# A change to a kernel

A Trainium2 kernel in Tile. Each change is traced through the code before it is run; then its result is given, and at the end why.

## The inputs

From the reference program:

~~~python
D_MODEL = 1024
BATCH = 1
SEQ = 1024
DEPTH = 1
D_CONV_BR = D_MODEL
CONV_A_WIDTH = 3
SSM_EXPAND = 2
D_SSM = SSM_EXPAND * D_MODEL
SSM_HEAD_DIM = 64
SSM_HEADS = D_SSM // SSM_HEAD_DIM
SSM_GROUPS = 4
HEADS_PER_GROUP = SSM_HEADS // SSM_GROUPS
SSM_STATE = 128
SSM_CONV_WIDTH = 4
SSM_CHUNK = 128
D_XBC = D_SSM + 2 * SSM_GROUPS * SSM_STATE
SPLIT_SIZES = (
    D_CONV_BR,
    D_CONV_BR,
    D_CONV_BR,
    D_CONV_BR,
    D_SSM,
    D_XBC,
    SSM_HEADS,
    D_MODEL,
    D_MODEL,
)
N_IN = sum(SPLIT_SIZES)
DEEPNORM_ALPHA = (2 * DEPTH) ** 0.25
DEEPNORM_BETA = (8 * DEPTH) ** -0.25
LN_EPS = 1e-5
RMS_EPS = 1e-5
DT_MIN = 1e-3
DT_MAX = 1e-1
A_INIT_MIN = 1.0
A_INIT_MAX = 16.0
kernel_name = "hybrid_shortconv_ssd_gated_merge_deepnorm"
_drawn_inputs = setup_inputs
def setup_inputs(seed: int = 0) -> dict:
    key = jax.random.key(seed)
    ks = jax.random.split(key, 20)
    f32 = jnp.float32
    nrm = lambda k, shape, s: jax.random.normal(k, shape, f32) * s
    x = jax.random.normal(ks[0], (BATCH, SEQ, D_MODEL), f32)
    ln_in_g = 1.0 + nrm(ks[1], (D_MODEL,), 0.02)
    ln_in_b = nrm(ks[2], (D_MODEL,), 0.02)
    w_in = nrm(ks[3], (DEPTH, D_MODEL, N_IN), D_MODEL ** -0.5)
    conv_a_w = nrm(ks[4], (DEPTH, CONV_A_WIDTH, D_CONV_BR), CONV_A_WIDTH ** -0.5)
    w_a_out = nrm(ks[5], (DEPTH, D_CONV_BR, D_MODEL), DEEPNORM_BETA * D_CONV_BR ** -0.5)
    conv_s_w = nrm(ks[6], (DEPTH, SSM_CONV_WIDTH, D_XBC), SSM_CONV_WIDTH ** -0.5)
    conv_s_b = nrm(ks[7], (DEPTH, D_XBC), 0.01)
    u = jax.random.uniform(ks[8], (DEPTH, SSM_HEADS), f32)
    dt0 = jnp.exp(u * (math.log(DT_MAX) - math.log(DT_MIN)) + math.log(DT_MIN))
    dt_bias = dt0 + jnp.log(-jnp.expm1(-dt0))
    a_log = jnp.log(jax.random.uniform(ks[9], (DEPTH, SSM_HEADS), f32, A_INIT_MIN, A_INIT_MAX))
    d_skip = 1.0 + nrm(ks[10], (DEPTH, SSM_HEADS), 0.1)
    norm_s_g = 1.0 + nrm(ks[11], (DEPTH, D_SSM), 0.02)
    w_s_out = nrm(ks[12], (DEPTH, D_SSM, D_MODEL), DEEPNORM_BETA * D_SSM ** -0.5)
    w_o = nrm(ks[13], (DEPTH, D_MODEL, D_MODEL), DEEPNORM_BETA * D_MODEL ** -0.5)
    ln_g = 1.0 + nrm(ks[14], (DEPTH, D_MODEL), 0.02)
    ln_b = nrm(ks[15], (DEPTH, D_MODEL), 0.02)
    return {"x": x, "ln_in_g": ln_in_g, "ln_in_b": ln_in_b, "w_in": w_in,
            "conv_a_w": conv_a_w, "w_a_out": w_a_out, "conv_s_w": conv_s_w, "conv_s_b": conv_s_b,
            "dt_bias": dt_bias, "a_log": a_log, "d_skip": d_skip, "norm_s_g": norm_s_g,
            "w_s_out": w_s_out, "w_o": w_o, "ln_g": ln_g, "ln_b": ln_b}
def setup_inputs(seed=0):
    import zlib
    import numpy as np
    out = dict(_drawn_inputs(seed))
    spreads = {}
    factors = {'conv_s_b': 8.0, 'd_skip': 4.519, 'norm_s_g': 8.0, 'ln_g': 2.878, 'ln_b': 2.865}
    for name, (base, spread) in spreads.items():
        noise = np.random.default_rng([zlib.crc32(name.encode()), seed]).standard_normal(out[name].shape)
        drawn = base * np.exp(spread * noise) if base else spread * noise
        out[name] = __import__('jax').numpy.asarray(drawn.astype(out[name].dtype))
    for name, factor in factors.items():
        out[name] = (out[name] * factor).astype(out[name].dtype)
    return out
~~~

## The kernel

This version passes the check below. Parts that the changes do not touch are left out, as marked.

~~~python
from contextlib import ExitStack
import concourse.bass as bass
import concourse.tile as tile
from concourse import mybir
from concourse._compat import with_exitstack
F32 = mybir.dt.float32
F32R = mybir.dt.float32r
AF = mybir.ActivationFunctionType
ALU = mybir.AluOpType
PSUM = bass.MemoryType.PSUM
P = 128
L = 1024
D = 1024
KT = D // P
HALF = 512
NCH = 8
H = 32
G = 4
HD = 64
HG = 4
ALPHA = 2.0 ** 0.25
EPS = 1e-5
T_U, T_B, T_C, T_ZA, T_ZS, T_X, T_BM, T_CM, T_GA, T_GS = 0, 8, 16, 24, 32, 48, 64, 68, 72, 80
C_CW, C_CB, C_CA, C_LG, C_LB, C_NG, C_D = 0, 96, 120, 144, 152, 160, 176
@with_exitstack
def trunk_kernel(ctx: ExitStack, tc: tile.TileContext, x, w_in, w_dt, w_a, w_s, w_o, par, con,
                 dt_bias, a_log, ln_in_g, ln_in_b, ln_g, ln_b, out):
    nc = tc.nc
    V, S, Gp, PE, SP = nc.vector, nc.scalar, nc.gpsimd, nc.tensor, nc.sync
    def dram(name, n):
        return [tc.dram_tile([P, L], F32, name=f"{name}{j}") for j in range(n)]
# ... lines 32 to 37 left out
    cst = ctx.enter_context(tc.tile_pool(name="cst", bufs=1))
    con_t = cst.tile([P, 512], F32, name="con_t")
    ident, upper, slow, ones = (con_t[:, i * P:(i + 1) * P] for i in range(4))
    par_t = cst.tile([P, 192], F32, name="par_t")
    def pc(col):
        return par_t[:, col:col + 1]
    eps_t = cst.tile([P, 1], F32, name="eps_t")
    V.memset(eps_t, EPS)
    mv_t = cst.tile([P, NCH, 2], F32, name="mv_t")
    rs_t = cst.tile([P, NCH], F32, name="rs_t")
    nb_t = cst.tile([P, NCH], F32, name="nb_t")
    dt_t = cst.tile([P, H, NCH], F32, name="dt_t")
    cum_t = cst.tile([P, H, NCH], F32, name="cum_t")
    dte_t = cst.tile([P, H, NCH], F32, name="dte_t")
    cdec_t = cst.tile([P, H, NCH], F32, name="cdec_t")
    def rsqrt(pool, r, v, n, tag):
        ve = pool.tile([P, n], F32, tag=tag + "a", name=tag + "a")
        q = pool.tile([P, n], F32, tag=tag + "b", name=tag + "b")
        S.activation(q, v, AF.Sqrt, bias=eps_t, scale=1.0)
        V.tensor_scalar(ve, v, EPS, -0.5, ALU.add, ALU.mult)
        V.reciprocal(r, q)
        if n == 1:
            V.scalar_tensor_tensor(q, r, ve, r, ALU.mult, ALU.mult)
        else:
            V.tensor_tensor(q, r, r, ALU.mult)
            V.tensor_tensor(q, q, ve, ALU.mult)
        V.scalar_tensor_tensor(r, q, 1.5, r, ALU.add, ALU.mult)
    def finish_stats(pool, st, mv, rs, nb, tag):
        V.bn_aggr(mv, st)
        rsqrt(pool, rs, mv[:, 1:2], 1, tag)
        V.scalar_tensor_tensor(nb, mv[:, 0:1], -1.0, rs, ALU.mult, ALU.mult)
    def sub_split(lo, full, hi, eng):
        return eng.tensor_tensor(lo, full, hi.bitcast(F32), ALU.subtract)
    def flat(t):
        return t.rearrange("p k f -> p (k f)")
    seen, behind = [None], {}
    def pin(keep):
        traced, new = nc.cur_bb.bb.instructions, []
        for ins in reversed(traced):
            if ins is seen[0]:
                break
            new.append(ins)
        seen[0] = traced[-1]
        for ins in reversed(new if keep else []):
            if ins.engine in behind:
                tc.add_manual_dep(ins, behind[ins.engine].name,
                                  mybir.DependencyInfo(mybir.DependencyClass.NoSync, mybir.DependencyReason.DATA),
                                  reason="pin")
            behind[ins.engine] = ins
    hp = tc.alloc_tile_pool(name="hp", bufs=1, side="right", reuse_waits="tile")
    ap = ctx.enter_context(tc.tile_pool(name="A", bufs=1, reuse_waits="tile"))
    pa = ctx.enter_context(tc.tile_pool(name="PA", bufs=1, space=PSUM, reuse_waits="tile"))
    est = tc.alloc_tile_pool(name="E", bufs=1, reuse_waits="tile")
    def unit(i, name):
        return hp.tile([P, 2, HALF], F32R, tag=f"q{i}", name=name)
    def full_unit(i, name):
        return hp.tile([P, L], F32, tag=f"q{i}", name=name)
    n_o = [0]
    def otile(name, i=None):
        if i is None:
            i = n_o[0] % 4
            n_o[0] += 1
        return ap.tile([P, L], F32, tag=f"O{i}", name=name)
    def cv(name):
        return ap.tile([P, L], F32, tag="cv", name=name, bufs=2)
    def rawt(name):
        return ap.tile([P, HALF], F32, tag="raw", name=name, bufs=8)
    def bank(tag, name):
        return pa.tile([P, HALF], F32, tag=tag, name=name, bufs={"U": 2, "yy": 2}.get(tag, 1))
    B = {}
    PLACE = {"t2": 0, "t1": 1, "t3": 2, "t4": 3}
    def b_unit(n, k):
        i = 4 * k + PLACE[n] if n in PLACE else 16 + 4 * ("b11", "b21", "b22").index(n) + k
        B[n, k] = unit(i, f"{n}_{k}")
        return B[n, k]
    POST = [16 + k for k in range(4)] + [20 + k for k in range(4)]
    POST += [4 * k + PLACE[n] for n in ("t2", "t1", "t3", "t4") for k in range(4)] + [24 + k for k in range(4)]
    PROD = {1: ("a11", "b11"), 2: ("a12", "b21"), 3: ("s4", "b22"), 4: ("a22", "t4"),
            5: ("s1", "t1"), 6: ("s2", "t2"), 7: ("s3", "t3")}
    def xp(i):
        return ("cv", T_X + 2 * i, T_X + 2 * i + 1)
    def zp(i):
        return ("zs", T_ZS + 2 * i, T_ZS + 2 * i + 1)
    conv_pairs = [(("uc", T_U + i, T_C + i), ("bz", T_B + i, T_ZA + i)) for i in range(KT)]
    gates = [("ga", T_GA + 2 * i, T_GA + 2 * i + 1) for i in range(4)]
    gates += [("gs", T_GS + 2 * i, T_GS + 2 * i + 1) for i in range(4)]
    EARLY = 3
    pairs = [zp(0), zp(1), gates[0], ("cv", T_BM, T_CM), xp(0), xp(1)]
    group_at = {0: len(pairs) - 1}
    for g in range(1, G):
        pairs += [("cv", T_BM + g, T_CM + g), *conv_pairs[2 * g - 2], xp(2 * g), zp(2 * g),
                  *(conv_pairs[2 * g - 1] if g < G - 1 else ()), xp(2 * g + 1), zp(2 * g + 1)]
        group_at[g] = len(pairs) - 1
    pairs += [gates[1], *conv_pairs[5], gates[2], *conv_pairs[6], gates[3], *conv_pairs[7], *gates[4:]]
    NP = len(pairs)
    assert NP == 44
    items = [("p", p, j) for j in (1, 2, 3, 6, 5, 7, 4) for p in range(EARLY)]
    late = None
    for p in range(EARLY, NP):
        items += [("p", p, 1)] + ([late] if late else []) + [("p", p, j) for j in (2, 6, 5, 7, 4)]
# ... lines 138 to 140 left out
    WAVE = 3
# ... lines 142 to 145 left out
    LA, LF = 3, 5
    START = 7 * EARLY
    raws, s1s, ops = {}, {}, {}
    def fetch_block(i, w):
        blocks = raws.setdefault(("p", i), {})
        k0 = (int(w[2]) - 1) * HALF
        blocks[w] = est.tile([P, HALF], F32, name=f"e{i}_{w}") if i < 2 else rawt(f"raw{i}_{w}")
        SP.dma_start(blocks[w], w_in[pairs[i][int(w[1])], :, k0:k0 + HALF])
    def fetch(n):
        if n >= len(items) or items[n][:2] in raws or items[n] in raws:
            return
        kind, i, j = items[n]
        if kind == "p":
            for w in ("a11", "a12", "a21", "a22"):
                fetch_block(i, w)
        else:
            r = rawt(f"raw_{kind}{i}_{j}")
            SP.dma_start(r, w_a[i, :, j * HALF:(j + 1) * HALF] if kind == "a" else
                         w_s[4 * i + j // 2, :, j % 2 * HALF:(j % 2 + 1) * HALF])
            raws[items[n]] = r
    def combine(p):
# ... lines 167 to 169 left out
        s1, s2 = (est.tile([P, HALF], F32, name=f"e{n}_{p}") if p < 2 and n == "s1" else
                  r["a11"] if p < 2 else ap.tile([P, HALF], F32, tag=n, name=f"{n}_{p}") for n in ("s1", "s2"))
        eng = V if p == 1 else Gp
        fs = [lambda: eng.tensor_tensor(s1, r["a21"], r["a22"], ALU.add),
              lambda: eng.tensor_tensor(s2, s1, r["a11"], ALU.subtract),
              lambda: eng.tensor_tensor(r["a21"], r["a11"], r["a21"], ALU.subtract)]
        if p < 2:
            fs = [fs[0], fs[2], fs[1]]
        for i, f in enumerate(fs):
            ins = q(eng, f) if p < EARLY else f()
            if p == 2 and i == 0:
                tc.add_manual_dep(ins.ins, b22_done[0].name,
                                  mybir.DependencyInfo(mybir.DependencyClass.Sync, mybir.DependencyReason.DATA), reason="later")
        s1s[p] = {"s1": s1, "s3": r["a21"], "s2": s2}
    def combine_last(p):
        if "s4" in s1s[p]:
            return
        a12 = raws["p", p]["a12"]
        eng = V if p < 2 else Gp
        f = lambda: eng.tensor_tensor(a12, a12, s1s[p]["s2"], ALU.subtract)
        q(eng, f) if p < EARLY else f()
        s1s[p]["s4"] = a12
    def source(n):
        kind, i, j = items[n]
        if kind != "p":
            return raws[items[n]]
        which = PROD[j][0]
        if which[0] == "s":
            combine(i)
            if which == "s4":
                combine_last(i)
            return s1s[i][which]
        return raws["p", i][which]
    his = {}
    def prep_hi(n, eng=None):
        if n >= len(items) or n in his:
            return
        fetch(n)
        src = source(n)
        kind, i, j = items[n]
        hi = his[n] = ap.tile([P, 4, P], F32R, tag="whi", name=f"whi{kind}{i}_{j}", bufs=LA + 1)
        if eng is None and 2 * EARLY <= n < START:
            q(S, lambda: S.activation(flat(hi), src, AF.Copy))
        elif eng is None:
            S.activation(flat(hi), src, AF.Copy)
        else:
            eng.tensor_copy(flat(hi), src)
    def prep_lo(n):
        if n >= len(items) or n in ops:
            return None
        kind, i, j = items[n]
        lo = ap.tile([P, 4, P], F32R, tag="wlo", name=f"wlo{kind}{i}_{j}", bufs=LA)
        ops[n] = his[n], lo
        return sub_split(flat(lo), source(n), flat(his[n]), V)
    def prep(n, eng=None):
        prep_hi(n, eng)
        return prep_lo(n)
# ... lines 227 to 230 left out
    def load_rows(s):
        xt = full_unit(s, f"x{s}")
        SP.dma_start(xt, x[s * P:(s + 1) * P, :])
        xs.append(xt)
# ... lines 235 to 255 left out
    wdt = est.tile([P, KT, 2 * H], F32R, name="wdt")
# ... lines 257 to 259 left out
    last = {}
    def q(eng, f):
        if eng in last:
            with tc.issue_after(last[eng].ins):
                ins = f()
        else:
            ins = f()
        last[eng] = ins
        return ins
    lst = {}
    def stats(s, i):
        if i == 0:
            lst[s] = cst.tile([P, 2, 6], F32, tag="lst", name=f"lst{s}", bufs=2)
        q(V, lambda: V.bn_stats(lst[s][:, i, :], xs[s][:, i * HALF:(i + 1) * HALF]))
        if i == 1:
            q(V, lambda: V.bn_aggr(mv_t[:, s, :], lst[s]))
    def factors(s, between=lambda: None):
        ss = slice(s, s + 2)
        ve, r0 = (cst.tile([P, 2], F32, tag=f"ln{i}", name=f"ln{i}_{s}") for i in range(2))
        r = rs_t[:, ss]
        q(S, lambda: S.activation(r0, mv_t[:, ss, 1], AF.Sqrt, bias=eps_t, scale=1.0))
        q(V, lambda: V.tensor_scalar(ve, mv_t[:, ss, 1], EPS, -0.5, ALU.add, ALU.mult))
        between()
        q(V, lambda: V.reciprocal(r, r0))
        q(V, lambda: V.tensor_tensor(r0, r, r, ALU.mult))
        q(V, lambda: V.tensor_tensor(r0, r0, ve, ALU.mult))
        q(V, lambda: V.scalar_tensor_tensor(r, r0, 1.5, r, ALU.add, ALU.mult))
        q(V, lambda: V.scalar_tensor_tensor(nb_t[:, ss], mv_t[:, ss, 0], -1.0, r, ALU.mult, ALU.mult))
    def norm(s, eng):
        xt, r, nb = xs[s], rs_t[:, s:s + 1], nb_t[:, s:s + 1]
        if eng is V:
            q(V, lambda: V.tensor_scalar(xt, xt, r, nb, ALU.mult, ALU.add))
        else:
            q(S, lambda: S.activation(xt, xt, AF.Identity, bias=nb, scale=r))
    hf = [{}, {}]
    def evac(hf_i, k, ps):
        if k % 4 not in hf[hf_i]:
            hf[hf_i][k % 4] = full_unit(8 + 2 * (k % 4) + hf_i, f"hf{hf_i}{k % 4}")
        full = hf[hf_i][k % 4][:, k // 4 * HALF:(k // 4 + 1) * HALF]
        q(S, lambda: S.activation(full, ps, AF.Identity, bias=pc(C_LB + k), scale=pc(C_LG + k)))
        name = {(0, 0): "b11", (0, 1): "b21", (1, 1): "b22"}.get((hf_i, k // 4))
        if name:
            u = b_unit(name, k % 4)
            q(V, lambda: V.tensor_copy(u[:, 0, :], full))
            q(V, lambda: sub_split(u[:, 1, :], full, u[:, 0, :], V))
    for s in (0, 1):
        stats(s, 0)
        stats(s, 1)
    trs = [bank(t, f"tr0{i}") for i, t in enumerate(("U", "cx", "yy", "yy", "U", "c4", "tr", "st"))]
    factors(0, lambda: stats(2, 0))
    norm(0, S)
# ... lines 311 to 316 left out
    norm(2, S)
    Gp.tensor_copy(wdt[:, :, 0:H], wdt_raw)
    Gp.tensor_tensor(wdt[:, :, H:], wdt_raw, wdt[:, :, 0:H].bitcast(F32), ALU.subtract)
    with tc.issue_after(last[V].ins):
        last[V] = prep(0, V)
    combine(0)
    for s in (0, 1, 3, 2):
        for k in range(KT):
            q(PE, lambda: PE.transpose(trs[k][:, s % 4 * P:(s % 4 + 1) * P], xs[s][:, k * P:(k + 1) * P], ident))
        for i in range(4 if s == 1 else 0):
            q(PE, lambda: PE.matmul(trs[7][:, 256:HALF], lhsT=warm[:, :P], rhs=warm[:, :256], start=True, stop=True))
    for k in range(KT):
        evac(0, k, trs[k])
# ... lines 330 to 343 left out
    def second_half(ks, tags):
        trs = {k: bank(t, f"tr1{k}") for k, t in zip(ks, tags)}
        for k in ks:
            for s in (4, 5, 7, 6):
                q(PE, lambda: PE.transpose(trs[k][:, s % 4 * P:(s % 4 + 1) * P], xs[s][:, k * P:(k + 1) * P], ident))
        for k in ks:
            evac(1, k, trs[k])
    def lower_quarter():
        combine_last(0)
        prep_hi(2 * EARLY)
        combine(1)
        q(V, lambda: prep_lo(2 * EARLY))
        second_half((4, 5, 6, 7), ("c4", "tr", "st", "cx"))
        b22_done.append(last[V].ins)
        combine_last(1)
        prep_hi(2 * EARLY + 1)
        q(V, lambda: prep_lo(2 * EARLY + 1))
    def upper_quarter():
        second_half((0, 1, 2, 3), ("cx", "st", "cx", "st"))
        prep_hi(2 * EARLY + 2)
    def quarter_sums():
        for k in range(4):
            b11, b21 = hf[0][k][:, :HALF], hf[0][k][:, HALF:]
            b12, b22 = hf[1][k][:, :HALF], hf[1][k][:, HALF:]
            tt = cv(f"t12_{k}"), cv(f"t34_{k}")
            t = {"t1": tt[0][:, :HALF], "t2": tt[0][:, HALF:], "t3": tt[1][:, :HALF], "t4": tt[1][:, HALF:]}
            V.tensor_tensor(t["t1"], b12, b11, ALU.subtract)
            V.tensor_tensor(t["t2"], b22, t["t1"], ALU.subtract)
            V.tensor_tensor(t["t3"], b22, b12, ALU.subtract)
            V.tensor_tensor(t["t4"], b21, t["t2"], ALU.subtract)
            for n in ("t2", "t1", "t3", "t4"):
                u = b_unit(n, k)
                S.activation(u[:, 0, :], t[n], AF.Copy)
                sub_split(u[:, 1, :], t[n], u[:, 0, :], V)
    def dt_project(hf_i):
        dps = bank("c4", f"dps{hf_i}")
        steps = [(k, "b11") for k in range(4)] + ([(k, "t1") for k in range(4)] if hf_i else [])
        steps += [(k, "b22" if hf_i else "b21") for k in range(4, KT)]
        for i, (k, n) in enumerate(steps):
            u = B[n, k % 4]
            PE.matmul(dps[:2 * H, :], lhsT=wdt[:, k, :], rhs=u[:, 0, :], start=(i == 0), stop=False)
            PE.matmul(dps[:2 * H, :], lhsT=wdt[:, k, :], rhs=u[:, 1, :], start=False, stop=(i == len(steps) - 1))
        S.activation(dT[hf_i][:2 * H, :], dps[:2 * H, :], AF.Copy)
    w4 = []
    def dt_turn():
        trd = bank("tr", "trd")
        trd3 = trd.rearrange("p (c h) -> p c h", c=NCH)
        for c in range(NCH):
            PE.transpose(trd3[:, c, :], dT[c // 4][:2 * H, c % 4 * P:(c % 4 + 1) * P], ident[:2 * H, :2 * H])
        w4.append(cv("w4").rearrange("p (i h c) -> p i h c", i=4, h=H))
        v = w4[0][:, 0]
        S.activation(v, trd3[:, :, 0:H].rearrange("p c h -> p h c"), AF.Copy)
        V.tensor_tensor(v, v, trd3[:, :, H:].rearrange("p c h -> p h c"), ALU.add)
        V.tensor_tensor(v, v, db_t.unsqueeze(2).to_broadcast([P, H, NCH]), ALU.add)
    def dt_steps():
# ... lines 399 to 401 left out
        S.activation(e, v, AF.Abs)
        S.activation(e, e, AF.Exp, bias=0.0, scale=-1.0)
        S.activation(al_t, al_t, AF.Exp)
        yield
        V.tensor_scalar(s1, e, 2.0, None, ALU.add)
        V.reciprocal(s2, s1)
        V.tensor_tensor(s1, e, s2, ALU.mult)
# ... lines 409 to 411 left out
        for i, d in enumerate((13, 11, 9, 7, 5, 3, 1)):
            V.tensor_tensor(e, e, s2, ALU.mult)
            V.tensor_scalar(e, e, 2.0 / d, None, ALU.add)
            if i % 2:
                yield
        V.tensor_tensor(e, e, s1, ALU.mult)
        V.tensor_scalar(v, v, 0.0, None, ALU.max)
        V.tensor_tensor(dt_t, v, e, ALU.add)
        V.scalar_tensor_tensor(s1, dt_t, -1.0, al_t.unsqueeze(2).to_broadcast([P, H, NCH]), ALU.mult, ALU.mult)
        yield
        yield
        pc1, pc2 = bank("tr", "pc1"), bank("st", "pc2")
        PE.matmul(pc1[:, 0:256], lhsT=upper, rhs=s1f, start=True, stop=True)
        PE.matmul(pc1[:, 256:512], lhsT=slow, rhs=s1f, start=True, stop=True)
# ... lines 426 to 430 left out
        for i in range(2):
            PE.transpose(pc2[:, 256 + i * P:256 + (i + 1) * P], cumf[:, i * P:(i + 1) * P], ident)
        ce = cv("ceT")
        cT, eT = (ce[:, i * 256:(i + 1) * 256].rearrange("p (i l) -> p i l", i=2) for i in range(2))
        V.tensor_copy(cT.rearrange("p i l -> p (i l)"), pc2[:, 256:512])
        S.activation(eT.rearrange("p i l -> p (i l)"), pc2[:, 256:512], AF.Exp)
        yield
        for i in range(2):
            rows = slice(i * 16, (i + 1) * 16)
            SP.dma_start(cum_d[rows, :].rearrange("h (c l) -> (h c) l", c=NCH), cT[:, i, :])
            SP.dma_start(ecum_d[rows, :].rearrange("h (c l) -> (h c) l", c=NCH), eT[:, i, :])
        yield
    kept, taken = {}, set()
    def take(p, o1, o2):
        kind, ta, tb = pairs[p]
        if kind == "uc":
            i = ta - T_U
            def scale():
                kept[i] = cv(f"acc{i}")
                S.activation(kept[i], o1, AF.Copy, scale=pc(C_CA + 3 * i + 2))
            def conv():
                acc = kept[i]
                for d in (1, 2):
                    V.scalar_tensor_tensor(acc[:, d:], o1[:, :L - d], pc(C_CA + 3 * i + 2 - d), acc[:, d:], ALU.mult, ALU.add)
# ... lines 455 to 457 left out
            def first():
                V.tensor_tensor(o1, o1, kept.pop(i), ALU.mult)
                S.activation(o2, o2, AF.Silu)
            steps = [first, lambda: V.tensor_tensor(o2, o2, o1, ALU.mult), lambda: SP.dma_start(ya_d[i], o2)]
        elif kind == "cv":
            o = {}
            def bias(t, r):
                j = t - T_X
                o[t] = cv(f"cv{t}")
                S.activation(o[t], r, AF.Identity, bias=pc(C_CB + j), scale=pc(C_CW + 4 * j + 3))
            def tap(t, r, d):
                c = C_CW + 4 * (t - T_X) + 3 - d
                V.scalar_tensor_tensor(o[t][:, d:], r[:, :L - d], pc(c), o[t][:, d:], ALU.mult, ALU.add)
            def close(t):
                j = t - T_X
                S.activation(o[t], o[t], AF.Silu)
                S.dma_start(xg_d[j // 4][:, j % 4, :] if j < 16 else bc_d[(j - 16) % 4][:, (j - 16) // 4, :], o[t])
            steps = [lambda: bias(ta, o1), lambda: (tap(ta, o1, 1), bias(tb, o2)), lambda: tap(ta, o1, 2),
                     lambda: tap(ta, o1, 3), lambda: (tap(tb, o2, 1), close(ta)), lambda: tap(tb, o2, 2),
                     lambda: tap(tb, o2, 3), lambda: close(tb)]
        else:
            def gate(t, r):
                S.activation(r, r, AF.Silu if kind == "zs" else AF.Sigmoid)
                S.dma_start({"zs": lambda: zs_d[(t - T_ZS) // 4][:, (t - T_ZS) % 4, :], "ga": lambda: sga_d[t - T_GA],
                             "gs": lambda: sgs_d[t - T_GS]}[kind](), r)
# ... lines 483 to 487 left out
        else:
            for d, f in enumerate(steps):
                later.setdefault(now[0] + d, []).append(f)
    later, now = {}, [0]
    sd = {}
    XT, ZS, BC, EM, YT, XD, XW, CB, BS, ST = ({} for _ in range(10))
    def srows(g, c):
        return slice(c * P, (c + 1) * P)
    def s_load(n):
        g, c = divmod(n, NCH)
        cs = srows(g, c)
        for i in range(2):
            EM[n, i] = sd["p"].tile([P, HG, P], F32, tag="em", name=f"em{n}_{i}", bufs=4)
            h0 = 8 * g + 4 * i
            SP.dma_start(EM[n, i], cum_d[h0:h0 + HG, cs].partition_broadcast(P))
        BC[n] = sd["p"].tile([P, 2, P], F32, tag="bc", name=f"bc{n}", bufs=2)
        SP.dma_start(BC[n], bc_d[g][:, :, cs])
    def s_load_x(n):
        g, c = divmod(n, NCH)
        XT[n] = sd["p"].tile([P, 4, P], F32, tag="x", name=f"xT{n}", bufs=2)
        SP.dma_start(XT[n], xg_d[g][:, :, srows(g, c)])
    def s_load_y(n):
        g, c = divmod(n, NCH)
        YT[n] = sd["p"].tile([P, 4, P], F32, tag="y", name=f"y{n}", bufs=2)
        if c > 0:
            for i in range(2):
                src = ecum_d[8 * g:8 * g + 8, srows(g, c)].rearrange("(t i) l -> i t l", i=2)[i]
                SP.dma_start(YT[n][i * HD:(i + 1) * HD], src.partition_broadcast(HD))
    def s_load_z(n):
        g, c = divmod(n, NCH)
        ZS[n] = sd["p"].tile([P, 4, P], F32, tag="z", name=f"z{n}", bufs=1)
        SP.dma_start(ZS[n], zs_d[g][:, :, srows(g, c)])
    def s_decay(n, i):
        g, c = divmod(n, NCH)
        em = EM[n, i]
        for h in range(HG):
            S.activation(em[:, h, :], em[:, h, :], AF.Relu, bias=cum_t[:, 8 * g + 4 * i + h, c:c + 1], scale=-1.0)
        for j in range(2 if i else 0):
            S.activation(EM[n, j], EM[n, j], AF.Exp, bias=0.0, scale=-1.0)
    def s_turn(n, i):
        g, c = divmod(n, NCH)
        ps = bank("tr", f"tr{n}_{i}")
        for t in range(2):
            PE.transpose(ps[:, t * P:(t + 1) * P], XT[n][:, 2 * i + t, :], ident)
        hs = slice(8 * g + 4 * i, 8 * g + 4 * i + HG)
        if i == 0:
            if c < NCH - 1:
                PE.transpose(ps[:, 256:384], BC[n][:, 0, :], ident)
            PE.matmul(ps[:, 384:512], lhsT=BC[n][:, 0, :], rhs=BC[n][:, 1, :], start=True, stop=True)
            CB[n] = sd["p"].tile([P, P], F32, tag="cb", name=f"cb{n}", bufs=1)
            V.tensor_tensor(CB[n], ps[:, 384:512], upper, ALU.mult)
            if c < NCH - 1:
                BS[n] = sd["p"].tile([P, P], F32, tag="bs", name=f"bs{n}", bufs=2)
                S.activation(BS[n], ps[:, 256:384], AF.Copy)
        xd = sd["p"].tile([P, HG, HD], F32, tag="xd", name=f"xd{n}_{i}", bufs=2)
        V.tensor_tensor(xd, ps[:, 0:256].rearrange("p (h d) -> p h d", h=HG),
                        dt_t[:, hs, c].unsqueeze(2).to_broadcast([P, HG, HD]), ALU.mult)
        XD[n, i] = xd
    def s_mask(n):
        for i in range(2):
            V.tensor_tensor(EM[n, i], EM[n, i], CB[n].unsqueeze(1).to_broadcast([P, HG, P]), ALU.mult)
    def s_weigh(n):
        g, c = divmod(n, NCH)
        for i in range(2 if c < NCH - 1 else 0):
            hs = slice(8 * g + 4 * i, 8 * g + 4 * i + HG)
            xw = XW[n, i] = sd["p"].tile([P, HG, HD], F32, tag="xw", name=f"xw{n}_{i}", bufs=2)
            Gp.tensor_tensor(xw, XD[n, i], dte_t[:, hs, c].unsqueeze(2).to_broadcast([P, HG, HD]), ALU.mult)
    YA, YB, NS_ = {}, {}, {}
    def s_main(n):
        g, c = divmod(n, NCH)
        YA[n] = bank("yy", f"ya{n}")
        if c > 0:
            YB[n] = bank("yy", f"yb{n}")
            for t in range(4):
                PE.matmul(YB[n][:, t * P:(t + 1) * P], lhsT=ST[g][:, t * P:(t + 1) * P], rhs=BC[n][:, 1, :],
# ... lines 563 to 568 left out
        if c < NCH - 1:
            st = bank("st", f"st{n}")
            for i in range(2):
                PE.matmul(st[:, i * 256:(i + 1) * 256], lhsT=BS[n], rhs=XW[n, i].rearrange("p h d -> p (h d)"),
                          start=True, stop=True)
            if c == 0:
                ST[g] = sd["p"].tile([P, HALF], F32, tag="S", name=f"S{g}", bufs=1)
                S.activation(ST[g], st, AF.Copy)
            else:
                s3 = ST[g].rearrange("p (h d) -> p h d", h=8)
                Gp.tensor_tensor(s3, s3, cdec_t[:, 8 * g:8 * g + 8, c].unsqueeze(2).to_broadcast([P, 8, HD]), ALU.mult)
                NS_[n] = st
    def s_state(n):
        if n in NS_:
            g = n // NCH
            V.tensor_tensor(ST[g], NS_[n], ST[g], ALU.add)
    def s_rows(n):
        g, c = divmod(n, NCH)
        y = YT[n].rearrange("p t l -> p (t l)")
        if c > 0:
            V.tensor_tensor(y, YB[n], y, ALU.mult)
            V.tensor_tensor(y, YA[n], y, ALU.add)
        else:
            S.activation(y, YA[n], AF.Copy)
    def s_gate(n):
        g, c = divmod(n, NCH)
        y = YT[n]
        for t in range(4):
            V.scalar_tensor_tensor(y[:, t, :], XT[n][:, t, :], pc(C_D + 4 * g + t), y[:, t, :], ALU.mult, ALU.add)
    def s_gate_z(n):
        V.tensor_tensor(YT[n], YT[n], ZS[n], ALU.mult)
    def s_square(n):
        S.activation(ZS[n], YT[n], AF.Square)
    def s_fold(n):
        z = ZS[n]
        Gp.tensor_tensor(z[:, 0:2, :], z[:, 0:2, :], z[:, 2:4, :], ALU.add)
        Gp.tensor_tensor(z[:, 0, :], z[:, 0, :], z[:, 1, :], ALU.add)
    def s_store(n):
        g, c = divmod(n, NCH)
        SP.dma_start(gat_d[g][:, :, srows(g, c)], YT[n])
    MS, RR = {}, {}
    def s_sum(n):
        g, c = divmod(n, NCH)
        if c == 0:
            MS[g] = cst.tile([P, NCH], F32, tag="ms", name=f"ms{g}")
        ps = bank("tr", f"trs{n}")
        PE.matmul(ps[:, 256:257], lhsT=ZS[n][:, 0, :], rhs=ones[:, 0:1], start=True, stop=True)
        S.activation(MS[g][:, c:c + 1], ps[:, 256:257], AF.Copy, scale=1.0 / 512.0)
        if c == NCH - 1:
            RR[g] = cst.tile([P, NCH], F32, tag="rr", name=f"rr{g}")
            rsqrt(cst, RR[g], MS[g], NCH, "rq")
    def s_root(n):
        g, c = divmod(n, NCH)
        if c == NCH - 1:
            ps = bank("tr", f"trr{g}")
            PE.transpose(ps[:NCH, 256:384], RR[g], ident)
            row = sd["p"].tile([NCH, P], F32, tag="row", name=f"row{g}", bufs=1)
            S.activation(row, ps[:NCH, 256:384], AF.Copy)
            SP.dma_start(rst_d[g].squeeze(0).rearrange("(c p) -> c p", p=P), row)
    NS = G * NCH
    micro = []
    def stage(*fs):
        fs = [f for f in fs if f[1] < NS]
        if fs:
            micro.append((max(f[1] for f in fs) // NCH, fs))
    stage((s_load, 0), (s_load_x, 0))
    stage((s_load, 1), (s_load_x, 1), (s_load_y, 0))
# ... lines 636 to 640 left out
    for n in range(NS):
# ... lines 642 to 647 left out
        stage((s_sum, n), (s_store, n))
    stage((lambda n: None, NS - 1))
    stage((s_root, NS - 1))
    def start_post():
        sd["p"].release()
        xp_ = sd["x"] = tc.alloc_tile_pool(name="X", bufs=1, reuse_waits="tile")
        for k in range(KT):
            r = xtile(k % 7, f"ya{k}")
            SP.dma_start(r, ya_d[k])
            ya_raw[k] = r
    def turn_ya(k):
        halves("a", k, ya_raw[k], (2 * k, 2 * k + 1), eng=Gp)
    def xtile(i, name, dt=F32, shape=(P, L)):
        return sd["x"].tile(list(shape), dt, tag=f"x{i}", name=name)
    ya_raw, Y, sga, M, WO, sy = {}, {}, {}, {}, {}, {}
    def post_unit(i, name):
        return unit(POST[i], name) if i < 28 else xtile(i - 28, name, F32R, (P, 2, HALF))
    def halves(s, k, src, places, rest_later=False, eng=None):
        parts = [src[:, hf_i * HALF:(hf_i + 1) * HALF] for hf_i in range(2)]
        us = [post_unit(i, f"{s}_{k}{hf_i}") for hf_i, i in enumerate(places)]
        for hf_i in range(2):
            Y[s, k, hf_i] = us[hf_i]
            S.activation(us[hf_i][:, 0, :], parts[hf_i], AF.Copy)
        def rests():
            for u, part, e in zip(us, parts, (V, eng or V)):
                sub_split(u[:, 1, :], part, u[:, 0, :], e)
        if rest_later:
            later.setdefault(now[0] + 1, []).append(rests)
        else:
            rests()
    YP = list(range(16, 32)) + list(range(16))
    GT = [("x", 4), ("x", 5), ("x", 6), ("o", 2), ("o", 3)]
    rb_t = {}
    def place(where, name):
        kind, i = where
        return xtile(i, name) if kind == "x" else otile(name, i) if kind == "o" else cv(name)
    def prep_y(t):
        g, k = divmod(t, 4)
        if k == 0:
            rb_t[g] = cv(f"rb{g}")
            SP.dma_start(rb_t[g], rst_d[g].squeeze(0).partition_broadcast(P))
        rb = rb_t[g]
        y = place(GT[t % 5], f"gt{t}")
        SP.dma_start(y, gat_d[g][:, k, :])
        def work():
            V.scalar_tensor_tensor(y, y, pc(C_NG + t), rb, ALU.mult, ALU.mult)
            halves("y", t, y, YP[2 * t:2 * t + 2], True)
        later.setdefault(now[0] + 1, []).append(work)
    n_bank = [0]
    def pbank(name):
        n_bank[0] += 1
        return bank(("U", "cx", "yy", "tr", "U", "c4", "yy", "st")[n_bank[0] % 8], name)
    def mm3(ps, hi, lo, k, u, start, stop):
        PE.matmul(ps, lhsT=hi[:, k, :], rhs=u[:, 0, :], start=start, stop=False)
        PE.matmul(ps, lhsT=hi[:, k, :], rhs=u[:, 1, :], start=False, stop=False)
        PE.matmul(ps, lhsT=lo[:, k, :], rhs=u[:, 0, :], start=False, stop=stop)
    hcols = (slice(0, HALF), slice(HALF, L))
    abank = {}
    a0, s0 = item_at["a", 0, 0], item_at["s", 0, 0]
# ... lines 707 to 709 left out
    SG = [("x", 5), ("x", 6), ("x", 4), ("c", 0), ("c", 0), ("o", 2), ("o", 3), ("o", 1)]
    gy_at = {s0 + 5: 0, s0 + 7: 1, s0 + 9: 2}
    for j in range(WAVE, KT):
        gy_at[item_at["s", 1 if j == KT - 1 else 0, j]] = j
    def item_a(j, kh, hi, lo):
        if kh == 0:
            sga[j] = otile(f"sga{j}", j % 2)
            SP.dma_start(sga[j], sga_d[j])
        for hf_i in range(2):
            if kh == 0:
                abank[hf_i] = pbank(f"p_wa{j}_{hf_i}")
            for k in range(4):
                mm3(abank[hf_i], hi, lo, k, Y["a", 4 * kh + k, hf_i], kh == 0 and k == 0, kh == 1 and k == 3)
        if kh == 1:
            banks = dict(abank)
            def gate():
                for hf_i in range(2):
                    V.tensor_tensor(sga[j][:, hcols[hf_i]], banks[hf_i], sga[j][:, hcols[hf_i]], ALU.mult)
            sums.setdefault(now[0] + 1, []).append(gate)
            later.setdefault(now[0] + 2, []).append(lambda: SP.dma_start(yag_d[j], sga[j]))
    gy = {}
    def load_gy(j):
        M[j] = place(SG[j], f"sg{j}")
        SP.dma_start(M[j], sgs_d[j])
        gy[j] = otile(f"yg{j}", j % 2 if j < KT - 1 else 0)
        SP.dma_start(gy[j], yag_d[j])
    def split_m(j, hf_i, u):
        part = M[j][:, hcols[hf_i]]
        M[j, hf_i] = u
        S.activation(u[:, 0, :], part, AF.Copy)
        sub_split(u[:, 1, :], part, u[:, 0, :], V)
    raw_wo = {}
    def load_wo(k, hf_i):
        raw_wo[k, hf_i] = rawt(f"raw_wo{k}_{hf_i}")
        SP.dma_start(raw_wo[k, hf_i], w_o[k, :, hcols[hf_i]])
    def split_wo(k, hf_i, u, eng=None):
        WO[k, hf_i] = u
        r = raw_wo.pop((k, hf_i))
        S.activation(u[:, 0, :], r, AF.Copy)
        sub_split(u[:, 1, :], r, u[:, 0, :], eng or V)
    norm_t, res = {}, {}
    def load_norm(n, where, src):
        t = norm_t[n] = post_unit_f(*where, n)
        SP.dma_start(t, src.partition_broadcast(P))
    def post_unit_f(kind, i, name):
        return full_unit(POST[i], name) if kind == "q" else place((kind, i), name)
    RES = [("q", 2), ("q", 3), ("o", 0), ("o", 3), ("o", 1)]
    def load_res(s):
        r = res[s] = post_unit_f(*RES[s % 5], f"res{s}")
        SP.dma_start(r, x[s * P:(s + 1) * P, :])
    def residual(s):
        r = res[s]
        S.activation(r, r, AF.Identity, bias=nb_t[:, s:s + 1], scale=rs_t[:, s:s + 1])
        Gp.tensor_tensor(r, r, norm_t["ag"], ALU.mult)
        Gp.tensor_tensor(r, r, norm_t["ab"], ALU.add)
    def item_s(g, j, hi, lo):
        if g == 0:
            sy[j] = [pbank(f"p_ws{j}_{i}") for i in range(2)]
        ps = sy[j]
        for hf_i in range(2):
            for k in range(4):
                mm3(ps[hf_i], hi, lo, k, Y["y", 4 * g + k, hf_i], g == 0 and k == 0, g == G - 1 and k == 3)
        def evac():
            for hf_i in range(2):
                sl = hcols[hf_i]
                V.tensor_tensor(M[j][:, sl], ps[hf_i], M[j][:, sl], ALU.mult)
                V.tensor_tensor(M[j][:, sl], M[j][:, sl], gy[j][:, sl], ALU.add)
                if j == KT - 1:
                    split_m(j, hf_i, post_unit(31 if hf_i == 0 else 15, f"m{j}_{hf_i}"))
        if g == G - 1:
            if j == KT - 1:
                evac()
            else:
                sums.setdefault(now[0] + 1, []).append(evac)
        if j == KT - 1:
            if g < 2:
                for k in range(4 * g, 4 * g + 4):
                    load_wo(k, 0)
            else:
                for k in range(4 * (g - 2), 4 * (g - 2) + 4):
                    load_wo(k, 1)
            if g == 1:
                for k in range(4):
                    split_m(k, 0, post_unit(16 + k, f"m{k}_0"))
                    split_wo(k, 0, post_unit(20 + k, f"wo{k}_0"))
            if g == 2:
                for k in range(4):
                    if k < 3:
                        split_m(4 + k, 0, post_unit(24 + k, f"m{4 + k}_0"))
                    split_wo(4 + k, 0, post_unit(27 + k, f"wo{4 + k}_0"))
            if g == 3:
                for n, i, src in (("ag", 0, ln_in_g), ("ab", 1, ln_in_b)):
                    load_norm(n, ("q", i), src)
                for t in range(2):
                    load_res(t)
                for k in range(4):
                    split_wo(k, 1, post_unit(4 + k, f"wo{k}_1"))
    U, C4, O = {}, {}, {}
    EBANK = {(0, 1): "U", (1, 1): "yy", (2, 1): "yy", (0, 2): "cx", (1, 2): "U", (2, 2): "cx",
             (0, 3): "c4", (1, 3): "tr", (2, 3): "st", (0, 5): "cx", (1, 5): "tr", (2, 5): "st",
             (0, 4): "cx", (1, 4): "tr", (2, 4): "st"}
    def item_p(p, j, hi, lo):
        early = p < EARLY
        if j == 1:
            U[p] = bank(EBANK[p, 1] if early else "U", f"pU{p}")
            O[p] = [otile(f"oa{p}") if p != 2 else est.tile([P, L], F32, name="oa2"), None]
        if O[p][1] is None and (j == 7 or early and j == 5):
            O[p][1] = otile(f"ob{p}") if p != 2 else est.tile([P, L], F32, name="ob2")
        if j in (1, 6, 7):
            ps = U[p]
        elif early:
            ps = bank(EBANK[p, j], f"p{j}_{p}")
        elif j in (5, 3):
            if j == 5:
                C4[p] = bank("c4", f"p4_{p}")
            ps = C4[p]
        else:
            ps = bank("cx", f"p{j}_{p}")
        bn = PROD[j][1]
        for k in range(4):
# ... lines 830 to 839 left out
        def add(out, psum, more):
            f = lambda: V.tensor_tensor(out, psum, more, ALU.add)
            if early:
                f()
            else:
                sums.setdefault(now[0] + 1, []).append(f)
# ... lines 846 to 878 left out
    for n, (kind, i, j) in enumerate(items):
# ... lines 880 to 891 left out
        else:
            prep_hi(n + LA)
            prep_lo(n + LA - 1)
        hi, lo = ops.pop(n)
        ops[n] = None
        if kind == "p":
            item_p(i, j, hi, lo)
            if n == 2 * EARLY - 1:
                dt_project(0)
# ... lines 901 to 908 left out
            if n == START - 1:
                est.release()
                sd["p"] = tc.alloc_tile_pool(name="S", bufs=1, reuse_waits="tile")
        elif kind == "a":
            item_a(i, j, hi, lo)
            if i == 0 and j == 0:
                turn_ya(6)
                turn_ya(7)
        else:
            item_s(i, j, hi, lo)
        for t in y_at.get(n, ()):
            prep_y(t)
        if n in gy_at:
            load_gy(gy_at[n])
        if n == START - 1:
            dt_work = dt_steps()
        if n >= START and dt_work is not None and n != first_cv:
            if next(dt_work, "done") == "done":
                dt_work = None
        for f in sums.pop(n, ()):
            f()
        for f in later.pop(n, ()):
            f()
        if kind == "p" and n >= START:
            if micro:
                if group_at[micro[0][0]] in taken:
                    for f, *a in micro.pop(0)[1]:
                        f(*a)
                if not micro:
                    start_post()
            if i == NP - 1 and j in (2, 6, 5, 7, 4, 3):
                assert not micro
                turn_ya((2, 6, 5, 7, 4, 3).index(j))
        pin(n >= START)
    for n in norm_t.values():
        S.activation(n, n, AF.Copy, scale=ALPHA)
    residual(0)
    for k in range(4, KT):
        split_wo(k, 1, post_unit(4 + k, f"wo{k}_1"))
    residual(1)
    load_res(2)
    for k, i in enumerate((12, 13, 14, 33, 34, 32)):
        split_m(k, 1, post_unit(i, f"m{k}_1"))
    split_m(6, 1, ap.tile([P, 2, HALF], F32R, tag="cv", name="m6_1", bufs=2))
    load_norm("lg", ("c", 0), ln_g)
    load_norm("lb", ("o", 2), ln_b)
    residual(2)
    lg, lb = norm_t["lg"], norm_t["lb"]
    st = {}
    def project(s, i, lo, n):
        sl = slice(lo, lo + n)
        ps = pbank(f"p_wo{s}_{i}")[:, :n]
        for k in range(KT):
            mh, ml = (M[k, s // 4][:, v, s % 4 * P:(s % 4 + 1) * P] for v in range(2))
            w = WO[k, lo // HALF]
            cols = slice(lo % HALF, lo % HALF + n)
            PE.matmul(ps, lhsT=mh, rhs=w[:, 0, cols], start=(k == 0), stop=False)
            PE.matmul(ps, lhsT=mh, rhs=w[:, 1, cols], start=False, stop=False)
            PE.matmul(ps, lhsT=ml, rhs=w[:, 0, cols], start=False, stop=(k == KT - 1))
        V.tensor_tensor(res[s][:, sl], ps, res[s][:, sl], ALU.add)
        V.bn_stats(st[s][:, i, :], res[s][:, sl])
    def norm_out(s, n):
        last_row = s == NCH - 1
        r = res[s]
        mv = cst.tile([P, 2], F32, tag="mv", name=f"mv{s}", bufs=2)
        rs, nb = (cst.tile([P, 1], F32, tag="w" + n_, name=f"{n_}{s}", bufs=2) for n_ in ("rs", "nb"))
        finish_stats(cst, st[s][:, :n, :], mv, rs, nb, "lo")
        cut = 832 if last_row else 0
        if last_row:
            V.scalar_tensor_tensor(r[:, :cut], r[:, :cut], mv[:, 0:1], lg[:, :cut], ALU.subtract, ALU.mult)
            V.scalar_tensor_tensor(r[:, :cut], r[:, :cut], rs, lb[:, :cut], ALU.mult, ALU.add)
            S.dma_start(out[s * P:(s + 1) * P, :cut], r[:, :cut])
        sl = slice(cut, D)
        S.activation(r[:, sl], r[:, sl], AF.Identity, bias=nb, scale=rs)
        Gp.tensor_tensor(r[:, sl], r[:, sl], lg[:, sl], ALU.mult)
        Gp.tensor_tensor(r[:, sl], r[:, sl], lb[:, sl], ALU.add)
        SP.dma_start(out[s * P:(s + 1) * P, sl], r[:, sl])
    for s in range(NCH):
        if s != 1:
            st[s] = cst.tile([P, 3, 6], F32, tag="st", name=f"st{s}", bufs=2)
        if s == 0:
            st[1] = cst.tile([P, 3, 6], F32, tag="st", name="st1", bufs=2)
            for i in range(2):
                for t in range(2):
                    project(t, i, i * HALF, HALF)
        elif s == NCH - 1:
            for i, (lo, n) in enumerate(((0, 512), (512, 256), (768, 256))):
                project(s, i, lo, n)
        elif s > 1:
            for i in range(2):
                project(s, i, i * HALF, HALF)
        if s + 3 < NCH:
            load_res(s + 3)
        norm_out(s, 3 if s == NCH - 1 else 2)
        if s + 3 < NCH:
            residual(s + 3)
        pin(True)
    sd["x"].release()
# ... lines 1007 to 1012 left out
    def tiles(m):
        k, n = m.shape
        return m.reshape(k // P, P, n // P, P).transpose(2, 1, 0, 3).reshape(n // P, P, k)
    def cols(m):
        return m.reshape(-1, P).T
# ... lines 1018 to 1040 left out
def kernel(**inputs):
    import numpy as _np
    import concourse.bacc as _bacc
    import concourse.tile as _tile
    from concourse import mybir as _mybir
    from concourse.bass_utils import run_bass_kernel_spmd as _run
    nc = _bacc.Bacc("TRN2", target_bir_lowering=False, num_devices=1)
    arrays, args = {}, []
    for name, a in _layout(inputs).items():
        a = _np.ascontiguousarray(a)
        arrays[f"in_{name}_dram"] = a
        args.append(nc.dram_tensor(f"in_{name}_dram", a.shape, _mybir.dt.from_np(a.dtype), kind="ExternalInput").ap())
    args.append(nc.dram_tensor("out_0_dram", (L, D), F32, kind="ExternalOutput").ap())
# ... lines 1054 to 1058 left out
~~~

## The check

Each version is built for the chip and then run in the instruction-level simulator with its race detector on. The run must end, and the outputs must be finite and agree with the reference within bounds. A version can fail by a data race, a semaphore race, a deadlock, NaN or inf, wrong values, a read of memory that it has not written, or a refusal by the build. The simulator fills memory that was never written with NaN and refuses most reads of bytes that still belong to an earlier tile. Tile gives a tile its slot at its first write; tiles of one tag take their slots in the order in which the code first writes them, while other ready work may be reordered; a deadlock over slots is found when the kernel is built.

## Change 1, to the kernel above

~~~diff
--- before.py
+++ after.py
@@ -62,10 +62,6 @@
             V.tensor_tensor(q, r, r, ALU.mult)
             V.tensor_tensor(q, q, ve, ALU.mult)
         V.scalar_tensor_tensor(r, q, 1.5, r, ALU.add, ALU.mult)
-    def finish_stats(pool, st, mv, rs, nb, tag):
-        V.bn_aggr(mv, st)
-        rsqrt(pool, rs, mv[:, 1:2], 1, tag)
-        V.scalar_tensor_tensor(nb, mv[:, 0:1], -1.0, rs, ALU.mult, ALU.mult)
     def sub_split(lo, full, hi, eng):
         return eng.tensor_tensor(lo, full, hi.bitcast(F32), ALU.subtract)
     def flat(t):
@@ -105,13 +101,13 @@
     def bank(tag, name):
         return pa.tile([P, HALF], F32, tag=tag, name=name, bufs={"U": 2, "yy": 2}.get(tag, 1))
     B = {}
-    PLACE = {"t2": 0, "t1": 1, "t3": 2, "t4": 3}
+    PLACE = {"t2": range(4), "t1": range(4, 8), "t3": range(9, 16, 2), "t4": range(8, 16, 2)}
     def b_unit(n, k):
-        i = 4 * k + PLACE[n] if n in PLACE else 16 + 4 * ("b11", "b21", "b22").index(n) + k
+        i = PLACE[n][k] if n in PLACE else 16 + 4 * ("b11", "b21", "b22").index(n) + k
         B[n, k] = unit(i, f"{n}_{k}")
         return B[n, k]
     POST = [16 + k for k in range(4)] + [20 + k for k in range(4)]
-    POST += [4 * k + PLACE[n] for n in ("t2", "t1", "t3", "t4") for k in range(4)] + [24 + k for k in range(4)]
+    POST += [PLACE[n][k] for n in ("t2", "t1", "t3", "t4") for k in range(4)] + [24 + k for k in range(4)]
     PROD = {1: ("a11", "b11"), 2: ("a12", "b21"), 3: ("s4", "b22"), 4: ("a22", "t4"),
             5: ("s1", "t1"), 6: ("s2", "t2"), 7: ("s3", "t3")}
     def xp(i):
@@ -362,19 +358,25 @@
         second_half((0, 1, 2, 3), ("cx", "st", "cx", "st"))
         prep_hi(2 * EARLY + 2)
     def quarter_sums():
+        b11, b21, b12, b22 = ([hf[i][k][:, j * HALF:(j + 1) * HALF] for k in range(4)] for i in range(2) for j in range(2))
+        tt = [cv(f"t2_{i}") for i in range(2)]
+        t2 = [tt[k // 2][:, k % 2 * HALF:(k % 2 + 1) * HALF] for k in range(4)]
+        def split(n, k, src):
+            u = b_unit(n, k)
+            q(S, lambda: S.activation(u[:, 0, :], src, AF.Copy))
+            q(V, lambda: sub_split(u[:, 1, :], src, u[:, 0, :], V))
         for k in range(4):
-            b11, b21 = hf[0][k][:, :HALF], hf[0][k][:, HALF:]
-            b12, b22 = hf[1][k][:, :HALF], hf[1][k][:, HALF:]
-            tt = cv(f"t12_{k}"), cv(f"t34_{k}")
-            t = {"t1": tt[0][:, :HALF], "t2": tt[0][:, HALF:], "t3": tt[1][:, :HALF], "t4": tt[1][:, HALF:]}
-            V.tensor_tensor(t["t1"], b12, b11, ALU.subtract)
-            V.tensor_tensor(t["t2"], b22, t["t1"], ALU.subtract)
-            V.tensor_tensor(t["t3"], b22, b12, ALU.subtract)
-            V.tensor_tensor(t["t4"], b21, t["t2"], ALU.subtract)
-            for n in ("t2", "t1", "t3", "t4"):
-                u = b_unit(n, k)
-                S.activation(u[:, 0, :], t[n], AF.Copy)
-                sub_split(u[:, 1, :], t[n], u[:, 0, :], V)
+            q(V, lambda: V.tensor_tensor(b11[k], b12[k], b11[k], ALU.subtract))
+            q(V, lambda: V.tensor_tensor(t2[k], b22[k], b11[k], ALU.subtract))
+            split("t2", k, t2[k])
+        for k in range(4):
+            split("t1", k, b11[k])
+        for k in range(4):
+            q(V, lambda: V.tensor_tensor(b11[k], b22[k], b12[k], ALU.subtract))
+            split("t3", k, b11[k])
+        for k in range(4):
+            q(V, lambda: V.tensor_tensor(t2[k], b21[k], t2[k], ALU.subtract))
+            split("t4", k, t2[k])
     def dt_project(hf_i):
         dps = bank("c4", f"dps{hf_i}")
         steps = [(k, "b11") for k in range(4)] + ([(k, "t1") for k in range(4)] if hf_i else [])
@@ -526,7 +528,7 @@
             S.activation(EM[n, j], EM[n, j], AF.Exp, bias=0.0, scale=-1.0)
     def s_turn(n, i):
         g, c = divmod(n, NCH)
-        ps = bank("tr", f"tr{n}_{i}")
+        ps = bank(("tr", "yy")[i], f"tr{n}_{i}")
         for t in range(2):
             PE.transpose(ps[:, t * P:(t + 1) * P], XT[n][:, 2 * i + t, :], ident)
         hs = slice(8 * g + 4 * i, 8 * g + 4 * i + HG)
@@ -620,7 +622,7 @@
     def s_root(n):
         g, c = divmod(n, NCH)
         if c == NCH - 1:
-            ps = bank("tr", f"trr{g}")
+            ps = bank("st", f"trr{g}")
             PE.transpose(ps[:NCH, 256:384], RR[g], ident)
             row = sd["p"].tile([NCH, P], F32, tag="row", name=f"row{g}", bufs=1)
             S.activation(row, ps[:NCH, 256:384], AF.Copy)
@@ -746,7 +748,8 @@
         WO[k, hf_i] = u
         r = raw_wo.pop((k, hf_i))
         S.activation(u[:, 0, :], r, AF.Copy)
-        sub_split(u[:, 1, :], r, u[:, 0, :], eng or V)
+        wo_done[0] = sub_split(u[:, 1, :], r, u[:, 0, :], eng or V).ins
+    wo_done = [None]
     norm_t, res = {}, {}
     def load_norm(n, where, src):
         t = norm_t[n] = post_unit_f(*where, n)
@@ -760,7 +763,10 @@
     def residual(s):
         r = res[s]
         S.activation(r, r, AF.Identity, bias=nb_t[:, s:s + 1], scale=rs_t[:, s:s + 1])
-        Gp.tensor_tensor(r, r, norm_t["ag"], ALU.mult)
+        ins = Gp.tensor_tensor(r, r, norm_t["ag"], ALU.mult)
+        if s == 0:
+            tc.add_manual_dep(ins.ins, wo_done[0].name,
+                              mybir.DependencyInfo(mybir.DependencyClass.Sync, mybir.DependencyReason.DATA), reason="later")
         Gp.tensor_tensor(r, r, norm_t["ab"], ALU.add)
     def item_s(g, j, hi, lo):
         if g == 0:
@@ -942,9 +948,9 @@
         pin(n >= START)
     for n in norm_t.values():
         S.activation(n, n, AF.Copy, scale=ALPHA)
-    residual(0)
     for k in range(4, KT):
         split_wo(k, 1, post_unit(4 + k, f"wo{k}_1"))
+    residual(0)
     residual(1)
     load_res(2)
     for k, i in enumerate((12, 13, 14, 33, 34, 32)):
@@ -972,14 +978,16 @@
         r = res[s]
         mv = cst.tile([P, 2], F32, tag="mv", name=f"mv{s}", bufs=2)
         rs, nb = (cst.tile([P, 1], F32, tag="w" + n_, name=f"{n_}{s}", bufs=2) for n_ in ("rs", "nb"))
-        finish_stats(cst, st[s][:, :n, :], mv, rs, nb, "lo")
-        cut = 832 if last_row else 0
+        cut = 704 if last_row else 0
+        sl = slice(cut, D)
+        V.bn_aggr(mv, st[s][:, :n, :])
+        rsqrt(cst, rs, mv[:, 1:2], 1, "lo")
+        V.scalar_tensor_tensor(nb, mv[:, 0:1], -1.0, rs, ALU.mult, ALU.mult)
+        S.activation(r[:, sl], r[:, sl], AF.Identity, bias=nb, scale=rs)
         if last_row:
             V.scalar_tensor_tensor(r[:, :cut], r[:, :cut], mv[:, 0:1], lg[:, :cut], ALU.subtract, ALU.mult)
             V.scalar_tensor_tensor(r[:, :cut], r[:, :cut], rs, lb[:, :cut], ALU.mult, ALU.add)
             S.dma_start(out[s * P:(s + 1) * P, :cut], r[:, :cut])
-        sl = slice(cut, D)
-        S.activation(r[:, sl], r[:, sl], AF.Identity, bias=nb, scale=rs)
         Gp.tensor_tensor(r[:, sl], r[:, sl], lg[:, sl], ALU.mult)
         Gp.tensor_tensor(r[:, sl], r[:, sl], lb[:, sl], ALU.add)
         SP.dma_start(out[s * P:(s + 1) * P, sl], r[:, sl])
~~~

### Trace

1. Hunks in order.
- `finish_stats` removed; its three lines move into `norm_out`.
- `PLACE`, `b_unit` and `POST`: new tag numbers q0 to q15 for t1 to t4.
- `quarter_sums`: rewritten over `hf[0]`, `hf[1]` and two "cv" tiles, with `q` chains on S and V.
- `s_turn`: the i=1 PSUM tile moves from "tr" (1 buffer) to "yy" (2 buffers).
- `s_root`: "tr" becomes "st" (1 buffer).
- `split_wo` records its last instruction in `wo_done`; `residual(0)` gets a Sync edge to it and is called after the `split_wo` loop.
- `norm_out`: `cut` goes from 832 to 704, and the S activation moves up.

2. Placement. t2 takes q0..3, t1 takes q4..7, t3 takes q9, 11, 13, 15, and t4 takes q8, 10, 12, 14. Together they cover 0..15 once each; b11, b21, b22 stay on 16..27. `POST` lists t2, t1, t3, t4 in the same name order, so `POST[8]` is still the home of t2_0 and `POST[20]` of t4_0. It remains a 28-entry permutation, and each post index still follows the same logical unit. Units and full units are both 4096 bytes per partition, so no space grows.

3. Does a new tag overwrite a live tenant? x rows s sit at q0..7 (`full_unit(s, ...)`). `hf[0][k]` sits at q(8+2k) and `hf[1][k]` at q(9+2k). t2 and t1 replace x rows, whose last printed readers before this point are the transposes of the first half and `second_half`. Those must be traced earlier, since `hf[1][0..3]`, read here, holds b12 only after `upper_quarter`. t3_k replaces `hf[1][k]`: the last read of it is `V.tensor_tensor(b11[k], b22[k], b12[k], ...)`, traced just before `split("t3", k, b11[k])`. The source of that split lies in `hf[0][k]`, a different slot. t4_k replaces `hf[0][k]`: the last uses are the t3 split and the b21 read into `t2[k]`, both traced earlier, and the t4 source is in cv. No release waits for an instruction traced after the write that needs it.

4. Values. The generator runs (i,j) = (0,0), (0,1), (1,0), (1,1), giving b11, b21, b12, b22: `evac` puts k//4 in the column half and the sequence half in `hf_i`, which matches the old slices. For k=0: b11 becomes b12-b11 (t1), t2 = b22-t1, t3 = b22-b12, t4 = b21-t2, the same formulas as before. Is original b11 still wanted once overwritten? The b11 unit was copied in `evac`, whose `tensor_copy` and `sub_split` read `full` earlier; k=0..3 of t2 use only their own k. t1 is read by its split before the third loop overwrites b11[k], and Tile tracks that write-after-read. t2[k] survives in cv until the fourth loop. The two cv tiles hold halves k = 0,1 and 2,3, all four distinct. Both remain live until t4, and no other cv tile is requested inside the function.

5. Do the `q` chains close a loop? Edges go from a new instruction to `last[eng]`, traced earlier. S writes hi after V's difference, and V's lo follows S. Every wait, slot waits included (step 3), points to an earlier instruction. The lambdas run at once inside `q`, so late binding of k does no harm. The new outputs in place (`b11[k]`, `t2[k]`) match their inputs element for element, all in SBUF with both inputs over 128 partitions.

6. `s_turn` on "yy". For i=1 the PE writes columns 0:256 and V reads them into `xd`; the i=0-only columns 256:512 are not touched, so nothing reads unwritten PSUM. Transposes and reads of one tile are ordered by Tile; the Trainium skill states that two engines on one bank and quadrant at once raise a collision, and two live tiles here have separate banks.

7. Could the slots deadlock? `s_main(n)` for c>0 takes both yy buffers (YA, YB), released by `s_rows(n)`. `pin` keeps each engine in traced order from START on. If `s_turn(n+1,1)` were traced between `s_main(n)` and `s_rows(n)`, the PE transpose would wait for a yy buffer, V's `xd` for the transpose, and V's `s_rows` behind `xd`: a cycle. If traced after `s_rows(n)`, the buffer returns after `xd`, and there is none. The lines that stage these (636 to 640 and 642 to 647) are left out. The printed lines do not settle it, so a residual risk stays, and it would appear at the build.

8. Other yy tenants: the first-half transposes of k=2 and k=3 and early U[1] and U[2] use yy, and are done with before the chunk work starts after START; later pairs use "U", "cx", "c4". `pbank` uses of yy come after `start_post`, which runs when `micro` is empty. At c=0 only YA is taken and S releases it in `s_rows`.

9. `s_root` on "st". It runs only for c=7, where `s_main` takes no st tile because of `if c < NCH - 1`. Its tile is written by the PE, read by S at once and freed. For the next group, st at c=0 is read inside `s_main` by `S.activation(ST[g], st, AF.Copy)`. A clash needs `s_root` between `s_main` and `s_state` of a chunk with c of 1 or more; even then the PE would wait for `s_state`, and S for the PE. For its operands V's `s_state` waits for the Gp decay of ST and the PE state product, neither of which is behind that S copy in the printed functions unless S feeds them first; what stands ahead of `s_state` in V's traced order, such as `xd` in step 7, is not covered by this. The last call, (s_root, 31), has no st after it. The dt tile pc2 on "st" ends before `s_main` needs dt.

10. `wo_done`. The list is bound after the `split_wo` definition but before any call. `pin` shows the direction: `add_manual_dep(ins, behind...)` puts the first behind the second. Here the Gp multiply waits for the V remainder of k=7, hf 1, traced in the loop now ahead of `residual(0)`. Does that split wait on residual(0)? It needs `raw_wo[7,1]`, loaded by `load_wo` in the g=3 branch, and post slots 8..11, whose earlier Y readers are PE products of `item_s`. Neither involves res[0], which sits at POST[2] and was loaded at g=3. `wo_done[0]` is never None when read. No cycle.

11. `norm_out`. nb and rs are written before the moved S activation. For s=7, S takes columns 704:1024 and V takes 0:704, with Gp on the S part and the two stores covering 704 and 320 columns: disjoint and complete. V's form (r-mean)*lg*rs+lb equals (r*rs+nb)*lg+lb. For s<7 cut is 0 and `sl` is the whole row. Stats for the row are taken in `project` before any of this. No printed caller of `finish_stats` remains.

12. Weighing. The rewrite of `quarter_sums`, the placement and the tail all hold on the printed lines. The riskiest new access is `s_turn(n,1)` in yy against YA/YB; its safety rests on unseen stage order, and the only fault found possible is a slot deadlock there. For t3 and t4, taking over the hf slots closes on the last read being traced before each split. The forecast is a pass, with deadlock as the alternative.

Verdict before the run: it passes the check (chance of passing: 77 in 100).

### Result

The version passed the check. It also gave the right result on a Trainium2 chip.

## Why change 1 passed

A near version deadlocked:

~~~text
DeadlockException: Deadlock detected!
Tile t2_2_639 (needed by I-640, InstActivation from kernel.py::366) is waiting for a slot of tag 'q8' of pool 'hp' (bufs=1); all of that tag's slots are held by hf00_286.
If the tiles on a line above must be live at the same time, raise bufs= for their tag or give some of them another tag.
  line 1062, in kernel: with _tile.TileContext(nc) as tc:
~~~

From that version to this one:

~~~diff
--- before.py
+++ after.py
@@ -102,11 +102,11 @@
         return pa.tile([P, HALF], F32, tag=tag, name=name, bufs={"U": 2, "yy": 2}.get(tag, 1))
     B = {}
-    PLACE = {"t2": 0, "t1": 1, "t3": 2, "t4": 3}
+    PLACE = {"t2": range(4), "t1": range(4, 8), "t3": range(9, 16, 2), "t4": range(8, 16, 2)}
     def b_unit(n, k):
-        i = 4 * k + PLACE[n] if n in PLACE else 16 + 4 * ("b11", "b21", "b22").index(n) + k
+        i = PLACE[n][k] if n in PLACE else 16 + 4 * ("b11", "b21", "b22").index(n) + k
         B[n, k] = unit(i, f"{n}_{k}")
         return B[n, k]
     POST = [16 + k for k in range(4)] + [20 + k for k in range(4)]
-    POST += [4 * k + PLACE[n] for n in ("t2", "t1", "t3", "t4") for k in range(4)] + [24 + k for k in range(4)]
+    POST += [PLACE[n][k] for n in ("t2", "t1", "t3", "t4") for k in range(4)] + [24 + k for k in range(4)]
     PROD = {1: ("a11", "b11"), 2: ("a12", "b21"), 3: ("s4", "b22"), 4: ("a22", "t4"),
             5: ("s1", "t1"), 6: ("s2", "t2"), 7: ("s3", "t3")}
@@ -373,9 +373,9 @@
             split("t1", k, b11[k])
         for k in range(4):
-            q(V, lambda: V.tensor_tensor(b12[k], b22[k], b12[k], ALU.subtract))
-            split("t3", k, b12[k])
+            q(V, lambda: V.tensor_tensor(b11[k], b22[k], b12[k], ALU.subtract))
+            split("t3", k, b11[k])
         for k in range(4):
-            q(V, lambda: V.tensor_tensor(b21[k], b21[k], t2[k], ALU.subtract))
-            split("t4", k, b21[k])
+            q(V, lambda: V.tensor_tensor(t2[k], b21[k], t2[k], ALU.subtract))
+            split("t4", k, t2[k])
     def dt_project(hf_i):
         dps = bank("c4", f"dps{hf_i}")
~~~

It holds because every unit written in `quarter_sums` takes a slot whose old tenant has no read traced later. The x rows sit on q0 to q7, `hf[0][k]` on q(8+2k) and `hf[1][k]` on q(9+2k). The new `PLACE` gives t2 q0 to q3 and t1 q4 to q7. It gives t3_k q(9+2k), after the last read of `hf[1][k]`, and t4_k q(8+2k), after the last read of `hf[0][k]`.

The near version kept `4 * k + PLACE[n]`, so t2_2 went to q8. The message names that tile, waiting on `hf00_286`. In its first loop the t2 split for k=2 precedes the later loops' reads of `hf[0][0]` for t1 and t4, and the `q` chains keep that order on S and V, so q8 could not be freed first. The rule is from the message: with `bufs=1`, a tile that must still be live blocks the next one of its tag.

The old kernel used the same formula safely: it finished all four terms for one k before the next, so hf00 had no reads left at k=2.

The second hunk matters with the new placement. Had t3's source stayed in `b12[k]`, or t4's in `b21[k]`, the unit would likely have waited for the slot of its own source (not run). `b11[k]` and `t2[k]` avoid that.

The trace in hindsight. The forecast was right. Step 3 decided it: it put t3_k on the slot of `hf[1][k]` and t4_k on that of `hf[0][k]`, after their last reads, with t3's split source in `hf[0][k]` and t4's in cv. That is the hazard the near version hit.

One sentence of step 9 is too wide: the last `s_root` call "has no st after it" holds only for the chunk work, because `pbank` hands out the "st" bank again later. Those later tiles only follow the S copy that frees it, so the verdict does not change.

Step 12 ranked `s_turn(n,1)` on "yy" as the riskiest access, but the near version's deadlock came at q8 in `quarter_sums`. Step 7 rested on left-out stage lines, and step 9 closed its "st" question with the words "unless S feeds them first". The successful build settles both for this version: no slot deadlock on "yy" or "st". Why the unseen order is safe stays unshown.

To carry over. When a loop over k that finishes all terms is split into one loop per term, check for each single-buffer tag that the old tenant's last read, including the new unit's own source, is traced before the new tile's first write needs the slot.
